# A change to a kernel

A Trainium2 kernel in raw Bass. Each change is traced through the code before it is run; then its result is given, and at the end why.

## The inputs

From the reference program:

~~~python
D_MODEL = 1024
BATCH = 1
SEQ = 512
DEPTH = 2
N_EVEN = (DEPTH + 1) // 2
N_ODD = DEPTH // 2
MEM_LEN = 256
NORM_EPS = 1e-6
MLA_HEADS = 8
MLA_NOPE = 64
MLA_ROPE = 32
MLA_QK = MLA_NOPE + MLA_ROPE
MLA_V = 64
MLA_Q_RANK = 384
MLA_KV_RANK = 256
ROPE_BASE = 10000.0
Q_BLOCK = 128
RW_HEADS = 8
RW_HEAD = 64
RW_DIM = RW_HEADS * RW_HEAD
RW_DECAY_LORA = 64
RW_AAA_LORA = 64
RW_GATE_LORA = 128
RW_LN_EPS = 64e-5
MLA_IN = MLA_Q_RANK + MLA_KV_RANK + MLA_ROPE
RW_IN = 3 * RW_DIM + RW_DECAY_LORA + RW_AAA_LORA + RW_GATE_LORA
EVEN_IN = MLA_IN + RW_IN
EVEN_MIX = MLA_HEADS * MLA_V + RW_DIM
SSM_INNER = 2 * D_MODEL
SSM_HEAD = 64
SSM_HEADS = SSM_INNER // SSM_HEAD
SSM_GROUPS = 4
SSM_STATE = 128
SSM_CONV = 4
SSM_CHUNK = 256
SSM_CONV_DIM = SSM_INNER + 2 * SSM_GROUPS * SSM_STATE
ODD_IN = SSM_INNER + SSM_CONV_DIM + SSM_HEADS
X_HEADS = 4
X_HEAD = 128
X_DIM = X_HEADS * X_HEAD
FFN_HIDDEN = -((-8 * D_MODEL) // (3 * 256)) * 256
CHUNK = 64
HEAD_DIM = 64
H_SPARSE = 8
def setup_inputs(seed=0):
    out = dict(first_inputs(seed))
    for name, value in second_inputs(seed + 1).items():
        if name != "x":
            out[name + "_2"] = value
    return out
def setup_inputs(seed=0):
    import zlib
    import numpy as np
    out = dict(_drawn_inputs(seed))
    spreads = {}
    factors = {'mla_q_norm': 6.497,
     'mla_kv_norm': 4.877,
     'mla_q_hnorm': 6.539,
     'mla_k_hnorm': 7.034,
     'rw_a0': 2.773,
     'rw_ln_b': 4.328,
     'ssm_conv_b': 2.854,
     'xa_norm_x': 6.011,
     'xa_norm_mem': 4.43,
     'xa_q_hnorm': 6.008,
     'xa_k_hnorm': 6.376,
     'mod_b_2': 4.435,
     'norm1_g_2': 7.006,
     'norm2_g_2': 5.481,
     'forget_bias_2': 2.905,
     'conv_b_2': 8.0,
     'final_g_2': 2.729}
    for name, (base, spread) in spreads.items():
        noise = np.random.default_rng([zlib.crc32(name.encode()), seed]).standard_normal(out[name].shape)
        drawn = base * np.exp(spread * noise) if base else spread * noise
        out[name] = jnp.asarray(drawn.astype(out[name].dtype))
    for name, factor in factors.items():
        out[name] = (out[name] * factor).astype(out[name].dtype)
    return out
~~~

## The kernel

This version passes the check below. Parts that the changes do not touch are left out, as marked.

~~~python
from contextlib import ExitStack
import numpy as np
import concourse.bass as bass
from concourse import mybir
F32 = mybir.dt.float32
F32R = mybir.dt.float32r
I32 = mybir.dt.int32
ALU = mybir.AluOpType
ACT = mybir.ActivationFunctionType
AX = mybir.AxisListType.X
ds = bass.ds
P = 128
S = 512
ST = S // P
D = 1024
DT = D // P
EPS = 1e-6
NEG = -1e30
MEM = 256
MT = MEM // P
H_MLA, NOPE, ROPE, V_MLA = 8, 64, 32, 64
QK = NOPE + ROPE
Q_RANK, KV_RANK = 384, 256
RW = 512
RT = RW // P
CH = 64
NCH = S // CH
ROW = 32
INNER, GROUPS, STATE, SSM_H, CONV = 2048, 4, 128, 32, 4
XBC = INNER + 2 * GROUPS * STATE
X_H, X_HD = 4, 128
FFN = 2816
FT = FFN // P
HD = 64
# ... lines 35 to 40 left out
A_CONST = A_RING + 2 * SLOT
A_WORK = A_CONST + 5760
# ... lines 43 to 48 left out
    def __init__(self, W, widths, col0=0, pair=0, tokens=0, parts=None):
# ... lines 50 to 52 left out
        self.parts = []
# ... lines 54 to 66 left out
    def __init__(self, job, c, t0, n, slot):
        self.job, self.c, self.t0, self.n, self.slot = job, c, t0, n, slot
class Link:
    def __init__(self, eng, sem):
        self.eng, self.sem, self.base, self.n = eng, sem, 0, 0
# ... lines 72 to 90 left out
        self.PS = ctx.enter_context(nc.psum_tensor("banks", [P, 8, 512], F32))
# ... lines 92 to 96 left out
        self.H = self.view(A_H, 8, 512)
# ... lines 98 to 157 left out
        for _ in range(n):
# ... lines 159 to 163 left out
    def __init__(self, k):
        self.k = k
# ... lines 166 to 178 left out
    def signals(self, n):
        out, self.free = self.free[:n], self.free[n:]
        return out if n > 1 else out[0]
class Stream:
    def __init__(self, k, jobs, halves_at, opening=(), beside=None, closing=(), idle_first=3):
        self.idle_first = idle_first
        self.k, self.jobs, self.opening, self.beside, self.closing = k, jobs, opening, beside, closing
        self.halves = k.split_view(halves_at, SLOTS, 2, SLICE)
        self.slices, self.chunks, tiles = [], [], 0
        for job, finish, hi, lo in jobs:
# ... lines 189 to 201 left out
    def bank(self, q, j):
        job, c = self.chunks[q][:2]
        if job.tokens:
            return self.k.PS[:, q % 2 * 4 + j, 0:job.widths[c]]
        return self.k.PS[0:min(P, job.widths[c] - j * P), q % 2 * 4 + j, :]
    def await_tile(self, eng, q, j):
        eng.wait_ge(self.tile_done, self.chunks[q][3] + j + 1)
    def await_slice(self, eng, s):
        q, job, c, t = self.slices[s][:4]
        if t == job.KT - 1:
            self.await_tile(eng, q, job.tiles(c) - 1)
# ... lines 213 to 221 left out
    def tensor(self, pe):
        k = self.k
        for part in self.opening:
            part.tensor(pe)
        k.keep_busy(pe, 7, self.idle_first)
        for s, (q, job, c, t, finish, hi, lo) in enumerate(self.slices):
            pe.wait_ge(self.rounded, s + 1)
            finish.ready(pe, c, t)
            if t == 0 and q >= 2:
                self.chunks[q - 2][2].await_free(pe, self.chunks[q - 2][1])
# ... lines 232 to 252 left out
        for part in self.closing:
# ... lines 254 to 266 left out
    def walk(self, ahead, side, rate, beside=iter(())):
# ... lines 268 to 271 left out
        for part in self.opening:
# ... lines 273 to 298 left out
    def scalar(self, act):
        for _job, finish, _hi, _lo in self.jobs:
            finish.begin(act)
        self.walk(lambda s: self.round_slice(act, s), lambda f, q, c: f.scalar(act, q, c), lambda f: f.rate,
                  self.beside.scalar(act, None, None) if self.beside else iter(()))
    def vector(self, dve):
        link = Link(dve, self.step)
        self.walk(lambda s: None, lambda f, q, c: f.vector(dve, link, q, c), lambda f: f.rate,
                  self.beside.vector(dve, link, None, None) if self.beside else iter(()))
    def run(self):
        k = self.k
        with k.stage() as st:
            self.rounded, self.slice_done, self.tile_done, self.step = st.signals(4)
            parts = [*self.opening, *(finish for _job, finish, _hi, _lo in self.jobs), *self.closing]
# ... lines 313 to 339 left out
class Finish:
    flush, rate, after = None, 2, None
    def of(self, stream, job):
        self.stream, self.job = stream, job
    def signals(self, st):
        self.freed = st.signals(1)
    def ready(self, pe, c, t):
# ... lines 347 to 351 left out
    def begin(self, act):
        pass
    def await_free(self, eng, c):
        eng.wait_ge(self.freed, c + 1)
    def tensor(self, pe, c, t):
        pass
    def tensor_end(self, pe):
        pass
    def scalar(self, act, q, c):
        yield from ()
# ... lines 362 to 373 stand in the diff
    def scalar(self, act, q, c):
        yield
        if self.side:
            yield from self.side.scalar(act, c)
    def vector(self, dve, link, q, c):
        n = self.job.tiles(c)
# ... lines 380 to 386 stand in the diff
            yield from self.side.vector(dve, link, c, self.freed)
class Halves:
    def __init__(self, T, src, hi, lo, after=None):
        self.T, self.src, self.hi, self.lo, self.after = T, src, hi, lo, after
    def signals(self, st):
        self.rounded, self.halved = st.signals(2)
    def tensor(self, pe):
        pass
    def scalar(self, act, q, c):
        for t in range(self.T):
            act.activation(self.hi(t), self.src(t), ACT.Copy).then_inc(self.rounded, 1)
            yield
    def vector(self, dve, link, q, c):
        for t in range(self.T):
            dve.wait_ge(self.rounded, t + 1)
            dve.tensor_tensor(self.lo(t), self.src(t), self.hi(t), ALU.subtract).then_inc(self.halved, 1)
# ... lines 403 to 409 left out
class Rms:
    def __init__(self, k, T, src, gain, halves, squares_at, n_squares, rows_at, tmp, n_tmp, dim, shift=None):
        self.k, self.T, self.src, self.gain, self.shift, self.turn = k, T, src, gain, shift, 0
# ... lines 413 to 415 left out
        self.dim, self.tmp, self.n_tmp = dim, tmp, n_tmp
# ... lines 417 to 420 left out
    def signals(self, st):
        (self.squared, self.summed, self.averaged, self.rooted, self.laid, self.spread, self.scaled, self.rounded,
         self.halved) = st.signals(9)
# ... lines 424 to 430 left out
    def square(self, act, t):
        if t >= self.n_squares:
            act.wait_ge(self.summed, self.tiles(t - self.n_squares + 1))
        act.activation(self.sq[:, t % self.n_squares, :], self.src(t), ACT.Square).then_inc(self.squared, 1)
    def sum(self, pe, t, bank):
        self.bank = bank
        pe.wait_ge(self.squared, self.tiles(t + 1))
# ... lines 438 to 447 left out
    def root_of(self, act):
        act.wait_ge(self.averaged, self.turn + 1)
        act.activation(self.root, self.mean, ACT.Sqrt).then_inc(self.rooted, 1)
    def round(self, act, t):
        act.wait_ge(self.scaled, self.tiles(t + 1))
        src = self.tmp(t % self.n_tmp)
# ... lines 454 to 458 left out
    def rest(self, dve, t):
        dve.wait_ge(self.rounded, self.tiles(t + 1))
        src = self.tmp(t % self.n_tmp)
# ... lines 462 to 469 left out
        for _ in range(steps):
# ... lines 471 to 474 left out
    def roots(self, dve, link):
        dve.wait_ge(self.summed, self.tiles(self.T))
        sums = self.bank.rearrange("p (t n) -> p t n", n=P)[:, :, 0]
        dve.tensor_scalar(self.mean, sums, 1.0 / self.dim, EPS, ALU.mult, ALU.add).then_inc(self.averaged, 1)
        dve.wait_ge(self.rooted, self.turn + 1)
# ... lines 480 to 487 left out
    def scale(self, dve):
# ... lines 489 to 502 left out
    def __init__(self, rms):
        self.rms = rms
    def signals(self, st):
        self.rms.signals(st)
    def tensor(self, pe):
        self.rms.k.keep_busy(pe, 6, 8)
    def scalar(self, act, q, c):
        for t in range(self.rms.T):
            self.rms.round(act, t)
            yield
# ... lines 513 to 516 left out
class AddToX(Finish):
    RIDES = 6
    def __init__(self, k, rms=None, gate=None, after=None, flush=None, ahead=None, rider=None, rms_later=False):
        self.k, self.rms, self.gate, self.after, self.flush, self.rms_later = k, rms, gate, after, flush, rms_later
        self.ahead, self.rider = ahead, rider
    def signals(self, st):
        self.added = st.signals(1)
        if self.rms:
            self.rms.signals(st)
    def first(self, c):
        return sum(self.job.tiles(i) for i in range(c))
    def await_free(self, eng, c):
        eng.wait_ge(self.added, self.first(c + 1))
        if self.rms and not self.rms_later and c == len(self.job.widths) - 1:
            eng.wait_ge(self.rms.scaled, self.rms.T)
        if self.rider and c == 0:
            self.rider.await_added(eng, self.RIDES)
# ... lines 534 to 581 left out
class Rider:
    STEPS = DT + 3
    HALF = DT // 2
    def __init__(self, k, l, slot_at, sum_at):
        cc, bc = k.cols["c_2"], k.cols[f"mod_b_2{l}"]
        self.k, self.out, self.bias, self.x = k, k.mod[l], k.par[:, bc:bc + 48], k.par[:, cc:cc + DT]
        self.slot, self.sum = k.view(slot_at, DT, 512), k.view(sum_at, 512)
        self.W = k.dram["mod_w_2"][l].rearrange("(t p) n -> p t n", p=P)
    def signals(self, st):
        self.first_loaded, self.second_loaded, self.first_used, self.summed, self.made, self.added = st.signals(6)
# ... lines 592 to 635 left out
class Gates(Finish):
    def __init__(self, G, forget, attend, index):
        self.index = index
        self.G, self.forget, self.attend = G, forget, attend
    def of(self, stream, job):
        super().of(stream, job)
        self.attend.gates = self
    def first(self, c):
        return sum(self.job.tiles(i) for i in range(c))
# ... lines 645 to 651 left out
    def scalar(self, act, q, c):
        for j in range(self.job.tiles(c)):
            self.stream.await_tile(act, q, j)
            ins = act.activation(self.G[:, self.first(c) + j, :], self.stream.bank(q, j), ACT.Sigmoid)
            if j == self.job.tiles(c) - 1:
                ins.then_inc(self.freed, 1)
# ... lines 658 to 664 left out
class Forget:
    LOW = 32
    ROWS = LOW + 8
    def __init__(self, k, T, l, at, rows_at, pick_at):
        self.k, self.T, self.bias = k, T, k.bc[f"forget_bias{l}"].unsqueeze(1).to_broadcast([P, ST, 8])
        self.a, self.b = k.view(at, ST, 8), k.view(at + 32, ST, 8)
        self.sums = k.view(at + 64, ST, self.ROWS)
        self.rows, self.pick = k.split_view(rows_at, S)[0:self.ROWS, :], k.split_view(pick_at, 8)[0:self.ROWS, :]
    def signals(self, st):
        self.step, self.ready, self.bent, self.summed, self.staged, self.turned, self.rounded, self.done = st.signals(8)
    def tensor(self, pe):
        pass
    def add_up(self, pe, bank):
        self.sum_bank = bank
        pe.wait_ge(self.ready, 3)
# ... lines 680 to 684 left out
    def scalar(self, act, q, c):
        act.wait_ge(self.ready, 1)
        act.activation(self.b, self.b, ACT.Exp).then_inc(self.bent, 1)
        act.wait_ge(self.ready, 2)
        act.activation(self.b, self.b, ACT.Ln).then_inc(self.bent, 1)
        yield
    def vector(self, dve, _link, q, c):
        self.link = link = Link(dve, self.step)
        link(dve.tensor_tensor(self.a, self.T[:, :, OFF_FF:OFF_FF + 8], self.bias, ALU.add))
        link(dve.tensor_scalar(self.b, self.a, -1.0, None, ALU.mult))
        dve.tensor_tensor(self.b, self.b, self.a, ALU.min).then_inc(self.ready, 1)
        dve.wait_ge(self.bent, 1)
        dve.tensor_scalar(self.b, self.b, 1.0, None, ALU.add).then_inc(self.ready, 1)
        dve.wait_ge(self.bent, 2)
        link(dve.tensor_scalar(self.a, self.a, 0.0, None, ALU.min))
        dve.tensor_tensor(self.a, self.a, self.b, ALU.subtract).then_inc(self.ready, 1)
# ... lines 701 to 719 left out
    def rest(self, dve):
        dve.wait_ge(self.rounded, 1)
        low = slice(self.LOW, self.ROWS)
        dve.tensor_tensor(self.rows[low, :], self.turn_bank[low, :], self.rows[low, :], ALU.subtract).then_inc(self.done, 1)
    def more(self, block):
        pass
class Head:
    def __init__(self, q, k, v, mask, keys, forget=None, number=0):
# ... lines 728 to 735 stand in the diff
        n, take = self.all_keys * P, Region(k, work_at)
        self.qT, self.kT = [take(S) for _ in range(2)], [take(n) for _ in range(2)]
        self.prob, self.probT = ([take(n) for _ in range(2)] for _ in range(2))
        self.sm = [take(n) for _ in range(2)] if masked else None
        self.out_tiles = [take(ST, P) for _ in range(2)]
        self.top, self.total, self.inv = take(8), take(8), take(8)
        self.end = take.at
    def signals(self, st):
        (self.q_turned, self.q_ready, self.k_turned, self.k_ready, self.scored, self.peaked, self.exped, self.p_turned,
         self.p_taken, self.mixed, self.out_done, self.o_turned, self.o_rounded, self.o_ready, self.step) = st.signals(15)
# ... lines 746 to 751 left out
    def keys(self, u):
        return self.key_tiles(u % ST) * P
    def new_keys(self, h):
        return h == 0 or self.heads[h].keys != self.heads[h - 1].keys
    def bank(self, n):
        return self.k.PS[:, n, :]
    def turned_o(self, u):
        h, t = divmod(u, ST)
        return h // self.per - 1 if t == 2 and h % self.per == 0 and h >= self.per else None
# ... lines 761 to 766 stand in the diff
    def await_keys_bank(self, pe, h):
        if self.heads[h].keys >= 1:
            pe.wait_ge(self.k_ready, self.heads[h].keys)
        if h >= 2 + self.per:
            pe.wait_ge(self.o_ready, (h - 2) // self.per)
    def turn_k(self, pe, h):
        self.await_keys_bank(pe, h)
        for t in range(self.all_keys):
            m = pe.transpose(self.bank(self.KB)[0:self.dk, t * P:(t + 1) * P], self.heads[h].k[:, t, :], self.k.ident)
# ... lines 776 to 781 left out
    def scores(self, pe, u):
# ... lines 783 to 788 left out
        pe.matmul(self.bank(self.SB[u % 2])[:, 0:n], self.qT[h % 2][0:self.dk, t * P:(t + 1) * P],
                  self.kT[keys % 2][0:self.dk, 0:n], start=True, stop=True).then_inc(self.scored, 1)
# ... lines 791 to 822 left out
    def go_on(self, pe):
        H = len(self.heads)
# ... lines 825 to 845 left out
    def take_q(self, act, h):
# ... lines 847 to 849 left out
        act.activation(self.qT[h % 2][0:self.dk, :], self.bank(self.QB)[0:self.dk, :], ACT.Copy,
                       scale=-self.scale).then_inc(self.q_ready, 1)
    def take_k(self, act, h):
# ... lines 853 to 858 left out
    def exps(self, act, u):
# ... lines 860 to 863 left out
        src = self.sm[u % 2] if self.masked else self.bank(self.SB[u % 2])
        act.activation(self.prob[u % 2][:, 0:n], src[:, 0:n], ACT.Exp, bias=self.top[:, u % 8:u % 8 + 1],
                       scale=-1.0, accum_out=self.total[:, u % 8:u % 8 + 1]).then_inc(self.exped, 1)
# ... lines 867 to 878 left out
    def scalar(self, act, q, c):
        self.begin_scalar(act)
        self.go_on_scalar(act)
        yield
    def go_on_scalar(self, act):
        H = len(self.heads)
# ... lines 885 to 916 left out
    def out(self, dve, link, u):
        h, t = divmod(u, ST)
        p, part = divmod(h, self.per)
# ... lines 920 to 929 left out
    def vector(self, dve, _link, q, c):
        H, link = len(self.heads), Link(dve, self.step)
# ... lines 932 to 953 left out
class StackedHeads(Attend):
    ASIDE = 16
    def __init__(self, k, heads, scale, split_at, work_at, few_at, out_tiles, twice, hi, lo, aside):
        self.k, self.heads, self.scale, self.hi, self.lo, self.aside = k, heads, scale, hi, lo, aside
        self.dk = self.dv = HD
        self.key_tiles, self.masked, self.per = (lambda t: t + 1), True, 2
        self.units = len(heads) * ST
        tiles = [k.split_view(at, S) for at in split_at]
# ... lines 962 to 967 left out
    def signals(self, st):
        super().signals(st)
        self.q_rounded, self.k_rounded, self.q_staged, self.k_staged = st.signals(4)
# ... lines 971 to 1019 left out
        bank, q = self.bank(self.SB[u % 2])[:, 0:n], slice(t * P, (t + 1) * P)
# ... lines 1021 to 1030 left out
    def scalar(self, act, q, c):
        self.go_on_scalar(act)
        yield
    def take_q(self, act, h):
# ... lines 1035 to 1040 left out
    def take_k(self, act, h):
# ... lines 1042 to 1058 left out
class Gated(Finish):
    def __init__(self, k, hid_hi, hid_lo, sg_at, rider, rider0, after=None, flush=None):
        self.k, self.hi, self.lo, self.after, self.flush = k, hid_hi, hid_lo, after, flush
        self.sg = k.view(sg_at, 4, S)
        self.rider, self.rider0 = rider, rider0
    def signals(self, st):
        self.bent, self.gated, self.made, self.rounded, self.halved = st.signals(5)
        if self.rider0 == 0:
            self.rider.signals(st)
# ... lines 1068 to 1071 left out
    def await_free(self, eng, c):
        self.rider.await_added(eng, self.rider0 + c)
# ... lines 1074 to 1114 left out
class Convolved(Finish):
    def __init__(self, k, l, tile0, hid_hi, hid_lo, cv_at, sg_at, after=None, flush=None):
        self.k, self.l, self.tile0, self.hi, self.lo, self.after, self.flush = k, l, tile0, hid_hi, hid_lo, after, flush
        self.cv, self.sg = k.view(cv_at, 4, S), k.view(sg_at, 2, S)
    def signals(self, st):
        self.begun, self.tapped, self.bent, self.made, self.rounded, self.halved = st.signals(6)
    def await_free(self, eng, c):
        eng.wait_ge(self.tapped, 4 * c + 4)
# ... lines 1123 to 1128 left out
    def scalar(self, act, q, c):
        if c >= 1:
            act.wait_ge(self.halved, 2 * c)
        for j in range(4):
            self.stream.await_tile(act, q, j)
            at = self.column(c, j)
            act.activation(self.cv[:, j, :], self.stream.bank(q, j), ACT.Identity, bias=col(self.k, f"conv_b_2{self.l}", at),
                           scale=col(self.k, f"conv_w_2{self.l}2", at)).then_inc(self.begun, 1)
# ... lines 1137 to 1179 left out
    def __init__(self, k, xbc, sg_at, after=None, flush=None, tile0=0, before=None):
        self.tile0, self.before = tile0, before
        self.k, self.xbc, self.sg, self.after, self.flush = k, xbc, k.view(sg_at, 4, S), after, flush
    def signals(self, st):
        self.begun, self.tapped, self.bent, self.made = st.signals(4)
# ... lines 1185 to 1189 left out
    def await_free(self, eng, c):
        eng.wait_ge(self.tapped, 4 * c + 4)
# ... lines 1192 to 1198 left out
        for _ in range(6):
# ... lines 1200 to 1236 left out
    def __init__(self, k, y, sg_at, norms, after=None, flush=None):
        self.k, self.y, self.sg, self.norms, self.after, self.flush = k, y, k.view(sg_at, 4, S), norms, after, flush
    def signals(self, st):
        self.bent, self.gated, self.made = st.signals(3)
        self.norms[0].signals(st)
        for turn, norm in enumerate(self.norms):
            norm.follow(self.norms[0], turn)
    def await_free(self, eng, c):
        eng.wait_ge(self.gated, 4 * c + 4)
        eng.wait_ge(self.norms[c].scaled, 4 * c + 4)
# ... lines 1247 to 1276 left out
        for _ in range(self.rate * (self.SUM - 2)):
# ... lines 1278 to 1293 left out
    def __init__(self, G, after=None, flush=None):
        self.G, self.after, self.flush = G, after, flush
    def signals(self, st):
        self.gated = st.signals(1)
    def await_free(self, eng, c):
        eng.wait_ge(self.gated, 4 * c + 4)
# ... lines 1300 to 1307 left out
    def __init__(self, G, first, hi, lo, after=None, flush=None):
        self.G, self.first, self.hi, self.lo, self.after, self.flush = G, first, hi, lo, after, flush
    def signals(self, st):
        self.gated, self.made, self.rounded, self.halved = st.signals(4)
    def await_free(self, eng, c):
        eng.wait_ge(self.gated, 4 * c + 4)
# ... lines 1314 to 1352 left out
    link(dve.scalar_tensor_tensor(out=t, in0=v, scalar=-0.5, in1=r, op0=ALU.mult, op1=ALU.mult))
    link(dve.tensor_tensor(t, t, r, ALU.mult))
    link(dve.scalar_tensor_tensor(out=r, in0=t, scalar=1.5, in1=r, op0=ALU.add, op1=ALU.mult))
def norm(k, src, T, group, dst, sq, n_sq, ones, dim, eps=EPS, width=S, gain=None, shift=None, r=None, eps_op=ALU.add):
# ... lines 1357 to 1361 left out
    with k.stage() as st:
        squared, summed, mean_ready, root_ready, sq_free, step, rr, done = st.signals(8)
# ... lines 1364 to 1408 left out
def setup(k):
# ... lines 1410 to 1436 left out
    k.bc = {}
# ... lines 1438 to 1443 left out
        k.bc[name] = k.const(ap.shape[0])
# ... lines 1445 to 1464 left out
    with k.stage() as st:
        (rows_in, x_ready, small_in, shapes, base_ready, turned, taken, step, sin_ready, ang_ready, rows_zero,
         picked, placed, mem_ready) = st.signals(14)
        rms = norm_even(k, None)
# ... lines 1469 to 1545 left out
        def _(pe):
# ... lines 1547 to 1549 left out
            for f in range(DT):
                if n >= 4:
                    pe.wait_ge(taken, n - 3)
# ... lines 1553 to 1557 left out
            for t in range(n_tiles):
                pe.wait_ge(taken, n - 3)
                pe.transpose(PS[:, n % 4, 0:P], staging[:, t, :], k.ident).then_inc(turned, 1)
                n += 1
            pe.wait_ge(taken, n - 3)
# ... lines 1563 to 1569 left out
        def _(dve):
# ... lines 1571 to 1574 left out
            by_tile = picks.rearrange("p (t j) -> p t j", j=ROW)
# ... lines 1576 to 1580 left out
            for n, (theta, half) in enumerate(((10000.0, ROPE // 2), (500000.0, 8))):
                if n == 1:
                    for f in range(DT):
                        dve.wait_ge(turned, f + 1)
                        dve.tensor_copy(k.X[:, f, :], PS[:, f % 4, :]).then_inc(taken, 1)
# ... lines 1586 to 1610 left out
            for t in range(n_tiles):
# ... lines 1612 to 1614 left out
                dve.tensor_copy(k.par[:, t * P:t * P + m], PS[:, n % 4, 0:m]).then_inc(taken, 1)
            n = DT + n_tiles
            dve.wait_ge(turned, n + 1)
            dve.tensor_copy(k.spread, PS[:, n % 4, 0:P]).then_inc(taken, 1)
            dve.wait_ge(taken, n)
# ... lines 1620 to 1637 left out
    shape = [P, ST, v.shape[2], half]
# ... lines 1639 to 1651 left out
    def __init__(self, k, at=A_WORK):
        self.k, self.at = k, at
# ... lines 1654 to 1658 left out
    def __init__(self, k, places):
        self.k, self.places, self.half = k, list(places), None
# ... lines 1661 to 1669 left out
class MemHalves:
    IDLE = 6
    def __init__(self, k, l, later, at, hi, lo):
        self.k, self.l, self.hi, self.lo = k, l, hi, lo
        self.idle = self.IDLE + later
        self.tmp = k.view(at, 3, MEM)
    def signals(self, st):
        self.scaled, self.rounded, self.halved = st.signals(3)
    def more(self, block):
        pass
    def scalar(self, act, q, c):
        for _ in range(self.idle):
            yield
        for t in range(DT):
            act.wait_ge(self.scaled, t + 1)
            act.activation(self.hi(t), self.tmp[:, t % 3, :], ACT.Copy).then_inc(self.rounded, 1)
            yield
    def vector(self, dve, link, q, c):
        for _ in range(self.idle):
            yield
        for t in range(DT + 1):
            if t < DT:
                if t >= 3:
                    dve.wait_ge(self.halved, t - 2)
                dve.tensor_scalar(self.tmp[:, t % 3, :], self.k.memT[:, t, :], col(self.k, f"xa_norm_mem{self.l}", t), None,
                                  ALU.mult).then_inc(self.scaled, 1)
            if t >= 1:
                dve.wait_ge(self.rounded, t)
                dve.tensor_tensor(self.lo(t - 1), self.tmp[:, (t - 1) % 3, :], self.hi(t - 1),
                                  ALU.subtract).then_inc(self.halved, 1)
            yield
    def await_high(self, eng, t):
        eng.wait_ge(self.rounded, t + 1)
# ... lines 1703 to 1736 stand in the diff
    h = split_tiles(k, A_WORK, A_WORK + DT * S)
    spare = k.view(spare_at, 3, S)
    rms = Rms(k, DT, lambda t: k.X[:, t, :], lambda t: col(k, f"xa_norm_x{l}", t), h, squares_at, 4, rows_at,
              lambda i: spare[:, i, :], 3, D)
    take = Region(k, A_WORK + 16 * S)
    q, kv = take(ST, 512), take(MT, 1024)
    mem_hi, mem_lo = (k.split_view(mem_halves_at + i * DT * MEM, DT, MEM) for i in range(2))
# ... lines 1744 to 1760 stand in the diff
           opening=[opening], beside=mem, closing=[attend], idle_first=0 if l == 0 else 6).run()
    rms = x_norm(k, lambda t: col(k, f"ffn_norm{l}", t), split_tiles(k, A_WORK, A_H), at=HID_AT + 8 * S)
    if l == 0:
        rms_next = x_norm(k, lambda t: col(k, "od_norm", t), odd_halves(k), dst=k.H)
        xbc = k.view(A_WORK, XBC // P, S)
        h = rms_next.hi, rms_next.lo
        dt, tmp, cum = odd_steps(k)
        mixed = Mixed(k, xbc, SCRATCH_AT + 7 * S, after=rms_next, flush=0)
        tail = [(plan["od_x"], mixed, *h), (plan["od_dt"], Steps(k, dt, tmp, cum), *h),
# ... lines 1770 to 1777 left out
HALVES_AT = A_WORK + 25472
HID_AT = A_WORK + 8 * S
SG_AT = A_WORK + 17280
SCRATCH_AT = SG_AT + 4 * S
# ... lines 1782 to 1786 left out
    hi, lo = k.split_view(hi_at, n, S), k.split_view(lo_at, n, S)
    return lambda t: hi[:, t, :], lambda t: lo[:, t, :]
def x_norm(k, gain, halves, shift=None, at=SCRATCH_AT, dst=None):
    if dst is None:
        spare = k.view(at + 7 * S, 3, S)
        tmp, n_tmp = (lambda i: spare[:, i, :]), 3
    else:
        tmp, n_tmp = (lambda i: dst[:, i, :]), DT
# ... lines 1795 to 1828 left out
    rms = x_norm(k, lambda t: col(k, "ev_norm", t), halves, at=at_tile(22))
    rms.rows = k.PS[:, 7, :]
    return rms
def even(k, plan):
    W = at_tile
    h = split_tiles(k, W(0), A_H)
    rms = norm_even(k, h)
    p = k.view(W(8), 14, S)
    c, c_hi, c_lo = k.view(W(38), 5, S), (8, 9, 10, 11, 16), (17, 18, 19, 20, 21)
    hi = lambda t: k.split_view(W(c_hi[t]), 1, S)[:, 0, :]
    lo = lambda t: k.split_view(W(c_lo[t]), 1, S)[:, 0, :]
# ... lines 1840 to 1845 left out
    squares = k.view(W(46), ST, H_MLA * QK)
# ... lines 1847 to 1852 left out
    heads = [Head(q[:, :, n * QK:(n + 1) * QK], kk[:, :, n * QK:(n + 1) * QK],
                  lambda t, n=n: v[:, t, n * V_MLA:(n + 1) * V_MLA], lambda t: k.causal[:, S - (t + 1) * P:S], n)
             for n in range(H_MLA)]
    def ready(pe):
        pe.wait_ge(prep.normed, 2)
        shifted.await_free(pe, 1)
    o_hi, o_lo = split_tiles(k, W(38), W(42), 4)
    attend = Attend(k, heads, QK ** -0.5, W(48), o_hi, o_lo, QK, V_MLA, lambda t: t + 1, ready, masked=True, idle_first=44)
# ... lines 1861 to 1869 left out
    tiles = k.view(W(0), 34, S)
# ... lines 1871 to 1877 left out
class Latents(Finish):
    def __init__(self, k, c, rope, k_rope, after, q_norm, kv_norm, memory):
        self.k, self.c, self.rope, self.k_rope, self.after, self.memory = k, c, rope, k_rope, after, memory
        self.q_norm, self.kv_norm = q_norm, kv_norm
    def signals(self, st):
        self.freed, self.rope_taken, self.rope_turned, self.rope_ready = st.signals(4)
        self.q_norm.signals(st)
        self.kv_norm.signals(st)
    def await_free(self, eng, c):
        eng.wait_ge(self.freed, c + 1)
        if c == 1:
            eng.wait_ge(self.kv_norm.scaled, 2)
            eng.wait_ge(self.rope_ready, 1)
# ... lines 1891 to 1911 left out
    def scalar(self, act, q, c):
        norm, first = (self.q_norm, 0) if c == 0 else (self.kv_norm, 3)
        for t in range(norm.T):
            self.stream.await_tile(act, q, t)
            bank = self.stream.bank(q, t)
            act.activation(self.c[:, first + t, :], bank, ACT.Copy)
            ins = act.activation(norm.sq[:, t, :], bank, ACT.Square).then_inc(norm.squared, 1)
# ... lines 1919 to 1937 left out
class Queries(Finish):
    def __init__(self, q, squares, latents, after):
        self.q, self.squares, self.latents, self.after = q, squares, latents, after
    def signals(self, st):
        self.squared = st.signals(1)
    def await_free(self, eng, c):
        eng.wait_ge(self.squared, 4 * c + 4)
# ... lines 1945 to 1958 left out
class KeysValues(Finish):
    def __init__(self, kk, v, squares, after):
        self.kk, self.squares, self.after = kk, squares, after
        self.heads = kk.rearrange("p t (h d) -> p t h d", d=QK)
        self.v = v.rearrange("p t (h d) -> p t h d", d=V_MLA)
    def signals(self, st):
        self.taken, self.squared = st.signals(2)
    def await_free(self, eng, c):
        eng.wait_ge(self.taken, 4 * c + 4)
    def scalar(self, act, q, c):
        heads = slice(4 * c, 4 * c + 4)
# ... lines 1970 to 1993 left out
    def signals(self, st):
        self.turned, self.squared, self.summed, self.averaged, self.rooted, self.laid, self.spread, self.scaled = st.signals(8)
# ... lines 1996 to 2055 left out
        self.k, self.squares, self.latents, self.queries, self.keys, self.tmp = k, squares, latents, queries, keys, tmp
# ... lines 2057 to 2061 left out
    def signals(self, st):
        self.memory.signals(st)
        self.rope_spread, self.reduced, self.averaged, self.logged, self.rooted, self.normed = st.signals(6)
# ... lines 2065 to 2114 left out
class Shifted(Finish):
    def __init__(self, k, p, tiles, bend=False):
        self.k, self.p, self.tiles, self.bend = k, p, tiles, bend
    def signals(self, st):
        self.begun, self.shifted = st.signals(2)
    def first(self, c):
        return sum(len(tiles) for tiles in self.tiles[:c])
    def await_free(self, eng, c):
        eng.wait_ge(self.shifted, self.first(c + 1))
    def scalar(self, act, q, c):
        for j, t in enumerate(self.tiles[c]):
            self.stream.await_tile(act, q, j)
            act.activation(self.p[:, t, :], self.stream.bank(q, j), ACT.Identity,
                           scale=self.k.mu_kept[:, t:t + 1]).then_inc(self.begun, 1)
# ... lines 2129 to 2142 left out
    def __init__(self, k, p, tiles, prep):
        super().__init__(k, p, tiles)
        self.prep = prep
        prep.shifted = self
# ... lines 2147 to 2154 left out
        def __init__(self, prep):
            self.prep = prep
        def signals(self, st):
            pass
# ... lines 2159 to 2164 left out
        def scalar(self, act, q, c):
            yield from self.prep.directions(act)
# ... lines 2167 to 2176 left out
    def signals(self, st):
        (self.loaded, self.squared, self.summed, self.averaged, self.logged, self.rooted, self.refined, self.made, self.taken,
         self.scanned, self.less, self.mixed, self.used, self.spread, self.placed, self.bonus_made, self.bonus_summed,
         self.bonus_taken, self.first_e, self.second_e, self.third_e, self.g_made) = st.signals(22)
# ... lines 2181 to 2342 left out
    def __init__(self, k, y, v, bonus, g, hi, lo):
        W = at_tile
        self.k, self.y, self.v, self.bonus, self.g, self.hi, self.lo = k, y, v, bonus, g, hi, lo
        self.sq, self.extra = k.view(W(12), RT, S), k.view(W(20), RT, S)
        self.mean, self.root, self.t = (k.view(W(n), S) for n in (24, 25, 26))
    def signals(self, st):
        (self.summed, self.centered, self.squared, self.var_summed, self.averaged, self.logged, self.rooted, self.refined,
         self.bonus_spread, self.bonus_used, self.spread, self.ready, self.rounded, self.halved) = st.signals(14)
# ... lines 2351 to 2354 left out
    def bank(self, t):
        return self.k.PS[:, (5, 6, 7, 4)[t], :]
# ... lines 2357 to 2694 left out
            def bank(i):
                return PS[:, i, :].rearrange("p (q n) -> p q n", n=P)
# ... lines 2697 to 2739 left out
            def bank(i, n=P):
                return PS[:, i, :].rearrange("p (q n) -> p q n", n=P)[:, :, 0:n]
# ... lines 2742 to 2883 left out
class Steps(Finish):
    def __init__(self, k, dt, tmp, cum, after=None, flush=None):
        self.k, self.after, self.flush = k, after, flush
        self.dt, self.tmp, self.cum = (v[0:SSM_H, :] for v in (dt, tmp, cum))
    def signals(self, st):
        self.freed, self.begun, self.bent = st.signals(3)
# ... lines 2890 to 2897 left out
    def vector(self, dve, link, q, c):
        k, dt, tmp, cum = self.k, self.dt, self.tmp, self.cum
# ... lines 2900 to 2933 left out
def state_space(k):
# ... lines 2935 to 2947 left out
    mask, parts = k.split_view(W(50), ST, P), k.split_view(W(51), S)
# ... lines 2949 to 2957 left out
    with k.stage() as st:
# ... lines 2959 to 3063 left out
        def _(act):
            def aux(kind, g, c, n, i):
# ... lines 3066 to 3071 left out
                elif kind == "CB":
                    act.wait_ge(cb_made, i)
                    if g >= 2:
                        act.wait_ge(masked, (g - 1) * HG)
# ... lines 3076 to 3102 left out
        def _(pool):
            for g in range(GROUPS):
# ... lines 3105 to 3112 left out
                for c in range(2):
                    pool.wait_ge(stated, 3 * g + c + 1)
                    dst = faded if c == 0 else mid
# ... lines 3116 to 3120 left out
        def _(dve):
# ... lines 3122 to 3145 left out
            def mask_head(n):
                dve.wait_ge(decayed, n + 1)
                dve.wait_ge(cb_taken, n // HG + 1)
                dve.tensor_tensor(dec[n % 4], dec[n % 4], cb[n // HG % 2], ALU.mult).then_inc(masked, 1)
# ... lines 3150 to 3206 left out
def gains(dve, link, k, l):
    parts = []
# ... lines 3209 to 3211 left out
    for gain, scale, _norm in parts:
        link.mark(dve.tensor_scalar(gain, scale, 1.0, None, ALU.add))
    link.wait()
    for gain, _scale, norm in parts:
        dve.tensor_tensor(gain, gain, norm, ALU.mult)
def first_norm(k, l):
    return x_norm(k, lambda t: k.gain1[l][:, t:t + 1], split_tiles(k, A_WORK, A_H), shift=lambda t: mod_col(k, l, 0, t))
class Rotated:
    DONE = {0: ((0, 8),), 1: ((OFF_KA, 1), (OFF_QI, 6)), 2: ((OFF_QI + 6 * HD, 2), (OFF_KI, 1))}
    def __init__(self, k, T, at):
        self.k, self.T, self.at = k, T, at
    def signals(self, st):
        pass
    def scalar(self, act, c):
        yield from ()
    def vector(self, dve, link, c, taken):
        if c in self.DONE:
            dve.wait_ge(taken, c + 1)
        for first, heads in self.DONE.get(c, ()):
            v = self.T[:, :, first:first + heads * HD].rearrange("p t (h d) -> p t h d", d=HD)
            yield from rotate(dve, link, v, 0, 8, self.k.cos[1], self.k.sin[1], self.k.view(self.at, 4 * ST * heads * 8))
def tokens_job(k, plan, l, rms):
    T = k.view(A_WORK + DT * S, ST, N_TOK)
    take = Take(lambda c, j: T[:, j, c * 512:min((c + 1) * 512, N_TOK)], after=rms, flush=0,
                side=Rotated(k, T, SCRATCH_AT))
    return plan[f"tok{l}"], take, rms.hi, rms.lo
def second(k, plan, l):
    h = split_tiles(k, A_WORK, A_H)
    take = Region(k, A_WORK + DT * S)
    T = take(ST, N_TOK)
# ... lines 3242 to 3258 left out
    attend = StackedHeads(k, heads, HD ** -0.5, [*index_rows[0:3], spare[0], index_rows[3], spare[1]], HALVES_AT, few_at,
# ... lines 3260 to 3277 left out
class IndexScores:
# ... lines 3279 to 3289 left out
    def signals(self, st):
        self.doubled, self.turned, self.k_up, self.q_up, self.scored, self.bent, self.added, self.ready = st.signals(8)
    def more(self, block):
        pass
    def bank(self, n):
        return self.k.PS[:, self.BANK[n % len(self.BANK)], :]
# ... lines 3296 to 3327 left out
    def take_q(self, act, i):
        act.wait_ge(self.turned, i + 2)
        act.activation(self.qT[i], self.bank(i), ACT.Copy).then_inc(self.q_up, 1)
    def scalar(self, act, q, c):
# ... lines 3332 to 3335 left out
        for t in range(1, self.LAST):
            for n, h, q in self.batch(t):
# ... lines 3338 to 3340 left out
                act.activation(self.rel[q][:, 0:(q + 1) * P], self.bank(n)[:, 0:(q + 1) * P], ACT.Relu,
                               scale=HD ** -0.5).then_inc(self.bent, 1)
# ... lines 3343 to 3345 left out
    def begin(self, dve):
        T = self.T
# ... lines 3348 to 3350 left out
        dve.tensor_scalar(wi, wi, self.HEADS ** -0.5, None, ALU.mult).then_inc(self.ready, 1)
    def vector(self, dve, link, q, c):
        dve.wait_ge(self.turned, 1)
        dve.tensor_copy(self.kT, self.bank(3)).then_inc(self.k_up, 1)
        dve.memset(self.score, 0.0).then_inc(self.ready, 1)
        dve.wait_ge(self.ready, 2)
# ... lines 3357 to 3367 left out
    def __init__(self, index):
        self.index = index
    def signals(self, st):
        pass
# ... lines 3372 to 3375 left out
    def scalar(self, act, q, c):
        yield from ()
# ... lines 3378 to 3382 left out
    def __init__(self, score, eight, forget):
        self.score, self.eight, self.forget = score, eight, forget
    def signals(self, st):
        pass
    def more(self, block):
        pass
    def scalar(self, act, q, c):
        yield from ()
# ... lines 3391 to 3433 left out
def finish(k, out):
    nc, PS = k.nc, k.PS
    src = k.H
    y = k.view(A_WORK, ST, D)
    with k.stage() as st:
        turned, taken, stored = st.signals(3)
# ... lines 3440 to 3474 left out
~~~

## The check

Each version is built for the chip and then run in the instruction-level simulator with its race detector on. The run must end, and the outputs must be finite and agree with the reference within bounds. A version can fail by a data race, a semaphore race, a deadlock, NaN or inf, wrong values, a read of memory that it has not written, or a refusal by the build. The simulator fills memory that was never written with NaN and refuses most reads of bytes that still belong to an earlier tile.

## Change 1, to the kernel above

~~~diff
--- before.py
+++ after.py
@@ -362,12 +362,18 @@
     def more(self, block):
         pass
 class Take(Finish):
-    def __init__(self, dst, after=None, flush=None, side=None, spreads=None):
+    def __init__(self, dst, after=None, flush=None, side=None, spreads=None, by_tile=False):
+        self.by_tile = by_tile
         self.dst, self.after, self.flush, self.side, self.spreads = dst, after, flush, side, spreads
     def signals(self, st):
         self.freed = st.signals(1)
         if self.side:
             self.side.signals(st)
+    def await_free(self, eng, c):
+        if self.by_tile:
+            self.side.await_copied(eng, c)
+        else:
+            super().await_free(eng, c)
     def tensor(self, pe, c, t):
         if self.spreads and t == 2:
             self.spreads.spread_roots(pe, self.spreads.bank)
@@ -380,7 +386,9 @@
         for j in range(n):
             self.stream.await_tile(dve, q, j)
             ins = dve.tensor_copy(self.dst(c, j), self.stream.bank(q, j))
-            if j == n - 1:
+            if self.by_tile:
+                ins.then_inc(self.side.copied, 1)
+            elif j == n - 1:
                 ins.then_inc(self.freed, 1)
             yield
         if self.side:
@@ -728,8 +736,9 @@
         self.q, self.k, self.v, self.mask, self.keys, self.forget, self.number = q, k, v, mask, keys, forget, number
 class Attend:
     QB, KB, SB, TB, OB = 2, 3, (6, 7), (0, 1), (4, 5)
-    def __init__(self, k, heads, scale, work_at, hi, lo, dk, dv, key_tiles, ready, masked=False, idle_first=0):
-        self.idle_first = idle_first
+    def __init__(self, k, heads, scale, work_at, hi, lo, dk, dv, key_tiles, ready, masked=False, idle_first=0,
+                 await_heads=None):
+        self.idle_first, self.await_heads = idle_first, await_heads
         self.k, self.heads, self.scale, self.hi, self.lo, self.ready = k, heads, scale, hi, lo, ready
         self.dk, self.dv, self.key_tiles, self.masked = dk, dv, key_tiles, masked
         self.per, self.units, self.all_keys = P // dv, len(heads) * ST, key_tiles(ST - 1)
@@ -761,6 +770,8 @@
     def turn_q(self, pe, h):
         if h >= 1:
             pe.wait_ge(self.q_ready, h)
+        if self.await_heads:
+            self.await_heads(pe, h)
         for t in range(ST):
             m = pe.transpose(self.bank(self.QB)[0:self.dk, t * P:(t + 1) * P], self.heads[h].q[:, t, :], self.k.ident)
         m.then_inc(self.q_turned, 1)
@@ -1703,34 +1714,47 @@
     def await_half(self, eng, t):
         eng.wait_ge(self.halved, t + 1)
 class HeadsNormed:
-    def __init__(self, src, H, dk, gain, tiles, tmp, r):
-        self.v = src.rearrange("p t (h d) -> p t h d", d=dk)
+    def __init__(self, src, H, dk, gain, tiles, tmp, r, parts=1, after=None):
+        self.src, self.v = src, src.rearrange("p t (h d) -> p t h d", d=dk)
         self.tv = tmp.rearrange("p (t h d) -> p t h d", h=H, d=dk)
+        self.squares = tmp.rearrange("p (t n) -> p t n", t=tiles)
         self.r, self.rv = r, r.rearrange("p (t h) -> p t h", h=H)
         self.mean, self.tmp = tmp[:, tiles * H:2 * tiles * H], tmp[:, 0:tiles * H]
-        self.dk, self.gain, self.shape = dk, gain, [P, tiles, H, dk]
+        self.dk, self.gain, self.tiles, self.H, self.parts, self.after = dk, gain, tiles, H, parts, after
     def signals(self, st):
-        self.averaged, self.rooted, self.normed = st.signals(3)
+        self.copied, self.squared, self.averaged, self.rooted, self.normed = st.signals(5)
+    def await_copied(self, eng, c):
+        eng.wait_ge(self.copied, self.tiles)
+    def await_heads(self, eng, h):
+        eng.wait_ge(self.normed, h * self.parts // self.H + 1)
     def scalar(self, act, c):
-        for _ in range(5):
+        if self.after:
+            act.wait_ge(self.after.normed, self.after.parts)
+        for j in range(self.tiles):
+            act.wait_ge(self.copied, j + 1)
+            act.activation(self.squares[:, j, :], self.src[:, j, :], ACT.Square).then_inc(self.squared, 1)
+            if j % 2:
+                yield
+        for _ in range(3):
             yield
         act.wait_ge(self.averaged, 1)
         act.activation(self.r, self.mean, ACT.Sqrt).then_inc(self.rooted, 1)
         yield
     def vector(self, dve, link, c, taken):
-        dve.wait_ge(taken, c + 1)
-        link(dve.tensor_tensor(self.tv, self.v, self.v, ALU.mult))
-        yield
+        dve.wait_ge(self.squared, self.tiles)
         link(dve.tensor_reduce(self.rv, self.tv, AX, ALU.add))
         dve.tensor_scalar(self.mean, self.r, 1.0 / self.dk, EPS, ALU.mult, ALU.add).then_inc(self.averaged, 1)
         yield
         dve.wait_ge(self.rooted, 1)
         inverse_root(dve, link, self.mean, self.r, self.tmp)
-        link(dve.tensor_tensor(self.v, self.v, self.rv.unsqueeze(3).to_broadcast(self.shape), ALU.mult))
-        yield
-        dve.tensor_tensor(self.v, self.v, self.gain.unsqueeze(1).unsqueeze(1).to_broadcast(self.shape),
-                          ALU.mult).then_inc(self.normed, 1)
-        yield
+        n = self.H // self.parts
+        shape = [P, self.tiles, n, self.dk]
+        for part in range(self.parts):
+            h = slice(part * n, part * n + n)
+            v = self.v[:, :, h, :]
+            link(dve.tensor_tensor(v, v, self.rv[:, :, h].unsqueeze(3).to_broadcast(shape), ALU.mult))
+            dve.tensor_tensor(v, v, self.gain.unsqueeze(1).unsqueeze(1).to_broadcast(shape), ALU.mult).then_inc(self.normed, 1)
+            yield
 O_HALVES_AT = A_WORK + 8 * S
 def cross_attention(k, plan, l, name, out_halves, opening, squares_at, rows_at, spare_at, halves_at, mem_at, mem_halves_at,
                     ahead=(), after=None):
@@ -1744,17 +1768,18 @@
     mem = MemHalves(k, l, sum(len(job.widths) * job.KT for job, *_ in ahead), mem_at, lambda t: mem_hi[:, t, :], lambda t: mem_lo[:, t, :])
     tmp, r = k.view(squares_at, 4 * S), k.view(rows_at, 16)
     normed_k = HeadsNormed(kv[:, :, 0:512], X_H, X_HD, k.bc[f"xa_k_hnorm{l}"], MT, tmp[:, 0:2 * S], r[:, 0:8])
-    normed_q = HeadsNormed(q, X_H, X_HD, k.bc[f"xa_q_hnorm{l}"], ST, tmp, r)
-    take_k = Take(lambda c, j: kv[:, j, 0:512], after=mem, side=normed_k, spreads=rms)
-    take_q = Take(lambda c, j: q[:, j, :], after=rms, flush=0, side=normed_q)
+    normed_q = HeadsNormed(q, X_H, X_HD, k.bc[f"xa_q_hnorm{l}"], ST, tmp, r, parts=2, after=normed_k)
+    take_k = Take(lambda c, j: kv[:, j, 0:512], after=mem, side=normed_k, spreads=rms, by_tile=True)
+    take_q = Take(lambda c, j: q[:, j, :], after=rms, flush=0, side=normed_q, by_tile=True)
     take_v = Take(lambda c, j: kv[:, j, 512:1024])
     o_halves = split_tiles(k, O_HALVES_AT, O_HALVES_AT + 4 * S, 4)
     heads = [Head(q[:, :, n * X_HD:(n + 1) * X_HD], kv[:, :, n * X_HD:(n + 1) * X_HD],
                   lambda c, n=n: kv[:, c, 512 + n * X_HD:512 + (n + 1) * X_HD], None, n) for n in range(X_H)]
     def ready(pe):
-        pe.wait_ge(normed_q.normed, 1)
+        normed_q.await_heads(pe, 0)
         take_v.await_free(pe, 0)
-    attend = Attend(k, heads, X_HD ** -0.5, A_WORK + 24 * S, *o_halves, X_HD, X_HD, lambda t: MT, ready, idle_first=20)
+    attend = Attend(k, heads, X_HD ** -0.5, A_WORK + 24 * S, *o_halves, X_HD, X_HD, lambda t: MT, ready, idle_first=6,
+                    await_heads=normed_q.await_heads)
     Stream(k, [*ahead, (plan[name], AddToX(k, rms=rms, after=after or opening, rms_later=True),
                         *out_halves), (plan[f"xk{l}"], take_k, mem.hi, mem.lo),
                (plan[f"xq{l}"], take_q, *h), (plan[f"xv{l}"], take_v, mem.hi, mem.lo)], halves_at,
~~~

### Trace

1. Hunks in order.
- `Take` gains `by_tile`. If set, each DVE copy increments `side.copied` instead of one final `freed`, and `await_free` goes to `side.await_copied`.
- `Attend.__init__` gains `await_heads`. `turn_q` calls it before transposing q into bank QB = 2.
- `HeadsNormed`: five semaphores instead of three. ACT now writes squares into `tmp`; DVE reduces them and scales in `parts` head groups. New names: `squares`, `src`, `after`, `tiles`, `H`.
- `cross_attention`: k keeps one part; q gets two parts and `after=normed_k`. `take_k` and `take_q` go by tile, `take_v` does not. `ready` uses `await_heads(pe, 0)`, and `idle_first` drops from 20 to 6.

2. Shapes. For k, `tmp[:, 0:2 * S]` is 1024 wide; `"p (t n) -> p t n"` with t=2 gives n=512, and `src` is `kv[:, :, 0:512]`, so `squares[:, j, :]` and `src[:, j, :]` are both [128, 512]. For q, 2048 splits into 4 x 512, matching `q`. The reduce reads `tv` as (t, 4, 128) over the same order, so each square meets its own head. `rv` is [128, tiles, 4]. ACT writes fp32 SBUF from fp32 SBUF, which is legal. This closes.

3. Copy counts. Is `copied` complete for every waiter? With MT = 2 k tiles, DVE increments to 1, then 2; q with ST = 4 goes to 4. ACT waits `self.copied, j + 1`, so its last wait is 2 or 4. `await_copied` waits for `self.tiles`, again 2 or 4. Each job has one chunk: k width 512, q width 512. All increments come from DVE instructions in one queue; the Trainium skill's PSUM page describes that queue as strict FIFO. No second producer meets the threshold. A count that ignores `c` is enough for one chunk.

4. PSUM reuse. Chunks alternate between banks 0-3 and 4-7 by `q % 2 * 4 + j`. xv has xk's parity and waits through `self.chunks[q - 2][2].await_free`, which becomes `copied >= 2`. Both copies out of xk's banks are then complete. Does the ACT square read PSUM? No: it reads `self.src`, the SBUF copy, so there is no new bank reader and no ACT/DVE bank collision. `take_v` has `by_tile=False` and still increments `freed` at j = n - 1, which `ready` awaits. The `freed` of k and q now never rises; the only printed reader was the removed `dve.wait_ge(taken, c + 1)`. Other `Take` users, such as `Rotated`, keep `freed`.

5. Squares buffer against its earlier users. `squares_at` also holds the four Rms square tiles, read by PE. Can ACT overwrite one too soon? `spread_roots` is called on PE at t == 2 of xk, after the sums that yielded the roots. Tile 0 of xk finishes only after t = 7, then DVE copies it and `copied` becomes 1. ACT's first new write waits for that, so the PE reads are behind it. `r` at `rows_at` is still first written by DVE, later than the same point.

6. k statistics inside `tmp`. DVE waits `squared >= 2`, reduces `tv` to `r` under `link`, then writes `mean` = tmp[:, 8:16], over squares already consumed. The reduce is linked, so the overwrite follows completion. ACT waits `averaged >= 1`, writes `r`, and raises `rooted`; DVE waits for it. The `inverse_root` lines shown keep their links.

7. From k to q in the shared `tmp`. Can ACT's q square at tmp[:, 0:512] race with DVE's `mean`, `tmp` or `r` of k? ACT executes `act.wait_ge(self.after.normed, self.after.parts)`, which is `normed_k.normed >= 1`. That increment sits on the final gain multiply, after the linked rv multiply, the last reader of `r`. The write is ordered. DVE's q reduce into `r` also follows its own k work and `squared >= 4`.

8. In-place scaling against the square reads. DVE changes `v` only after `squared` reaches 2 or 4, so every ACT read of the unscaled source is complete. In each part the rv multiply is linked before the gain multiply reads it. Parts use heads 0-1 and 2-3: columns 0-255 and 256-511, disjoint. Slices have up to three free dimensions: t, h, d. For rv they are step 4 x 4, step 1 x 2, step 0 x 128. The Trainium skill's DVE operand page names `s3s3d3_tt` as three 3-D patterns, and its SBUF page keeps partitions apart from the later dims, so three fit.

9. PE readers. `h * 2 // 4 + 1` gives 1, 1, 2, 2 for h = 0..3. Heads 0-1 need part 0 and heads 2-3 need part 1, as incremented. PE may transpose head 0 while DVE writes columns 256-511; the bytes differ. Does `turn_k` see normalized k? It names no k wait, but PE's `normed_q >= 1` follows DVE's wait on `squared`, whose ACT producer followed `normed_k >= 1`. The chain is complete. q's PSUM banks are also released, since the four copies precede `normed_q`.

10. Deadlock by program order. ACT's generator yields once, then waits `copied`. The k sequence on DVE is copy, copy, wait squared; ACT's is one yield, two squares and a yield, three yields, root. DVE reaches the `rooted` wait about one step earlier than before, and ACT also reaches the root one step earlier. For q, DVE reaches it two steps earlier while ACT stays at its seventh. Can ACT stall on weight slices behind a stalled DVE? During q's statistics the remaining slices are xv's, on the memory halves already needed for xk. ACT's `normed_k` wait precedes DVE's need for q squares, and DVE finishes k without q. Part of `walk` is left out, so the k phase beside `rms.round` cannot be fully closed; the printed orders make no cycle.

11. Subclass. `StackedHeads.__init__` does not call the base constructor in the printed lines and shows no `await_heads`. Would inherited `turn_q` find it? Lines 962-967 and 971-1019 are left out; they may set the name or override `turn_q`. The class visibly overrides `take_q`, `take_k` and `signals`, and carries stacked operands. No conclusion follows, but the risk stands. The plain `Attend` in `even` gets the default None.

12. `idle_first` and four more semaphores. The first only shortens idle filler on PE; every data dependency has a wait. The second adds 2 per `HeadsNormed`, four in this stage, and nothing shown suggests the stage list runs out.

13. Weighing. No printed access is unordered and no threshold is unreachable. The riskiest new access is ACT's q square into `tmp` still used for k, closed by `act.wait_ge(self.after.normed, self.after.parts)`. The remaining doubts are the unseen `StackedHeads.turn_q` and the unseen part of `walk`. The forecast is a pass.

Verdict before the run: it passes the check (chance of passing: 74 in 100).

### Result

The version passed the check. It also gave the right result on a Trainium2 chip.

## Why change 1 passed

A near version failed with a data race:

~~~text
PsumBankConflict: PSUM bank conflict (core 0): DVE READ(banks) and the earlier Activation READ(banks) both use PSUM bank 4, partitions 0-31, and nothing orders them: the earlier instruction is Activation instruction #528 and engine DVE is only synchronized with Activation instructions through #524.
Prior Instruction I-6311 : ACT Activation wait:S[stage0_signal2]>=9 out=[dt.float32@work_set+23552:[[31006, 128], [1, 512]]] in=[dt.float32@banks_set+2048:[[4096, 128], [1, 512]], 0, 1, 0] func=ActivationFunctionType.Square  update:S[stage0_signal29]++1
[cut]
~~~

From that version to this one (the hunks that bear on the fault; 3 others are left out):

~~~diff
--- before.py
+++ after.py
@@ -369,4 +370,9 @@
         if self.side:
             self.side.signals(st)
+    def await_free(self, eng, c):
+        if self.by_tile:
+            self.side.await_copied(eng, c)
+        else:
+            super().await_free(eng, c)
     def tensor(self, pe, c, t):
         if self.spreads and t == 2:
@@ -375,9 +381,5 @@
         yield
         if self.side:
-            yield from self.side.scalar(act, self.stream, q, c)
-    def await_free(self, eng, c):
-        eng.wait_ge(self.freed, c + 1)
-        if self.side:
-            self.side.await_squared(eng)
+            yield from self.side.scalar(act, c)
     def vector(self, dve, link, q, c):
         n = self.job.tiles(c)
@@ -385,5 +387,7 @@
             self.stream.await_tile(dve, q, j)
             ins = dve.tensor_copy(self.dst(c, j), self.stream.bank(q, j))
-            if j == n - 1:
+            if self.by_tile:
+                ins.then_inc(self.side.copied, 1)
+            elif j == n - 1:
                 ins.then_inc(self.freed, 1)
             yield
@@ -1712,5 +1716,5 @@
 class HeadsNormed:
     def __init__(self, src, H, dk, gain, tiles, tmp, r, parts=1, after=None):
-        self.v = src.rearrange("p t (h d) -> p t h d", d=dk)
+        self.src, self.v = src, src.rearrange("p t (h d) -> p t h d", d=dk)
         self.tv = tmp.rearrange("p (t h d) -> p t h d", h=H, d=dk)
         self.squares = tmp.rearrange("p (t n) -> p t n", t=tiles)
@@ -1719,15 +1723,15 @@
         self.dk, self.gain, self.tiles, self.H, self.parts, self.after = dk, gain, tiles, H, parts, after
     def signals(self, st):
-        self.squared, self.averaged, self.rooted, self.normed = st.signals(4)
-    def await_squared(self, eng):
-        eng.wait_ge(self.squared, self.tiles)
+        self.copied, self.squared, self.averaged, self.rooted, self.normed = st.signals(5)
+    def await_copied(self, eng, c):
+        eng.wait_ge(self.copied, self.tiles)
     def await_heads(self, eng, h):
         eng.wait_ge(self.normed, h * self.parts // self.H + 1)
-    def scalar(self, act, stream, q, c):
+    def scalar(self, act, c):
         if self.after:
             act.wait_ge(self.after.normed, self.after.parts)
         for j in range(self.tiles):
-            stream.await_tile(act, q, j)
-            act.activation(self.squares[:, j, :], stream.bank(q, j), ACT.Square).then_inc(self.squared, 1)
+            act.wait_ge(self.copied, j + 1)
+            act.activation(self.squares[:, j, :], self.src[:, j, :], ACT.Square).then_inc(self.squared, 1)
             if j % 2:
                 yield
@@ -1738,5 +1742,5 @@
         yield
     def vector(self, dve, link, c, taken):
-        self.await_squared(dve)
+        dve.wait_ge(self.squared, self.tiles)
         link(dve.tensor_reduce(self.rv, self.tv, AX, ALU.add))
         dve.tensor_scalar(self.mean, self.r, 1.0 / self.dk, EPS, ALU.mult, ALU.add).then_inc(self.averaged, 1)
@@ -1767,6 +1770,6 @@
     normed_k = HeadsNormed(kv[:, :, 0:512], X_H, X_HD, k.bc[f"xa_k_hnorm{l}"], MT, tmp[:, 0:2 * S], r[:, 0:8])
     normed_q = HeadsNormed(q, X_H, X_HD, k.bc[f"xa_q_hnorm{l}"], ST, tmp, r, parts=2, after=normed_k)
-    take_k = Take(lambda c, j: kv[:, j, 0:512], after=mem, side=normed_k, spreads=rms)
-    take_q = Take(lambda c, j: q[:, j, :], after=rms, flush=0, side=normed_q)
+    take_k = Take(lambda c, j: kv[:, j, 0:512], after=mem, side=normed_k, spreads=rms, by_tile=True)
+    take_q = Take(lambda c, j: q[:, j, :], after=rms, flush=0, side=normed_q, by_tile=True)
     take_v = Take(lambda c, j: kv[:, j, 512:1024])
     o_halves = split_tiles(k, O_HALVES_AT, O_HALVES_AT + 4 * S, 4)
~~~

The easiest place to break was the new ScalarE square. It now runs as `act.wait_ge(self.copied, j + 1)` followed by `act.activation(self.squares[:, j, :], self.src[:, j, :], ACT.Square)`. The source is the SBUF copy. `copied` rises on the DVE copy itself, through `ins.then_inc(self.side.copied, 1)`, so DVE is the only reader of the tile's PSUM bank and ACT follows it.

The near version squared `stream.bank(q, j)` after `stream.await_tile(act, q, j)`, while DVE copied the same bank after its own `await_tile`. Both waited only for the matmul. The message shows the Activation `Square` #528 reading bank 4 (`banks_set+2048`, 4 × 512 elements), with DVE synchronized only through #524. The other access is likely the `tensor_copy` in `Take.vector`; the message does not name it. The `Square`'s wait on `stage0_signal2` fits `tile_done`, the third of the stream's four signals.

The deciding rule is in the message and in the Trainium skill's PSUM page: two engines on one bank and quadrant must be ordered, reads against reads included. On PE's side, `await_copied` releases the bank, which suffices because no ACT read of it remains. The later in-place scaling of `src` waits for `squared`. The shared `tmp` is held for q by `act.wait_ge(self.after.normed, self.after.parts)`.

The trace in hindsight. The forecast was right. Step 4 decided it: the square reads `self.src`, so no second engine reads the bank. Step 13 ranked the shared `tmp` as riskiest instead; the near run points to the PSUM read.

Step 4 is false in "the only printed reader was the removed": the inherited `await_free`, `eng.wait_ge(self.freed, c + 1)`, also read it and is now redirected to `copied`.

Step 10 is false in "For q, DVE reaches it two steps earlier": six yields came before the `rooted` wait (four copies and two), now five, so one step.

Steps 10 and 11 left doubts on unprinted parts of `walk` and on `StackedHeads.turn_q`; the pass settles both for this build. Step 3's one chunk per job rested on widths not printed.

To carry over. When a second engine is given work on a matmul result, check whether it reads the PSUM bank beside the first engine with nothing ordering the two, even only to read; here it waits for the first engine's copy and reads that copy in SBUF.
